# A change to a kernel

A Trainium2 kernel in Tile. Each change is traced through the code before it is run; then its result is given, and at the end why.

## The inputs

From the reference program:

~~~python
D_MODEL = 1024
BATCH = 1
SEQ = 1024
DEPTH = 1
PLE_DIM = 256
HEAD_DIM = 64
FOX_HEADS = 8
SB_HEADS = 8
FOX_WIDTH = FOX_HEADS * HEAD_DIM
SB_WIDTH = SB_HEADS * HEAD_DIM
D_FF = 2816
Q_BLOCK = 128
EPS = 1e-6
FORGET_BIAS_INIT = 2.0
IN_SIZES = (FOX_WIDTH, FOX_WIDTH, FOX_WIDTH, FOX_HEADS, SB_WIDTH, SB_WIDTH, SB_WIDTH, D_MODEL, D_MODEL)
IN_WIDTH = 3 * FOX_WIDTH + FOX_HEADS + 3 * SB_WIDTH + 2 * D_MODEL
kernel_name = "hybrid_fox_stickbreak_macaron_ple"
_drawn_inputs = setup_inputs
def setup_inputs(seed: int = 0) -> dict:
    key = jax.random.key(seed)
    ks = jax.random.split(key, 24)
    def w(k, shape, fan_in):
        return jax.random.normal(k, shape, jnp.float32) * (fan_in ** -0.5)
    def gain(k, shape):
        return 1.0 + 0.05 * jax.random.normal(k, shape, jnp.float32)
    L = DEPTH
    return {
        "x": jax.random.normal(ks[0], (BATCH, SEQ, D_MODEL), jnp.float32),
        "p": jax.random.normal(ks[1], (DEPTH, BATCH, SEQ, PLE_DIM), jnp.float32),
        "ffn1_norm": gain(ks[2], (L, D_MODEL)),
        "ffn1_w_gate": w(ks[3], (L, D_MODEL, D_FF), D_MODEL),
        "ffn1_w_up": w(ks[4], (L, D_MODEL, D_FF), D_MODEL),
        "ffn1_w_down": w(ks[5], (L, D_FF, D_MODEL), D_FF),
        "mix_norm": gain(ks[6], (L, D_MODEL)),
        "w_in": w(ks[7], (L, D_MODEL, IN_WIDTH), D_MODEL),
        "forget_bias": FORGET_BIAS_INIT + 0.1 * jax.random.normal(ks[8], (L, FOX_HEADS), jnp.float32),
        "q_norm": gain(ks[9], (L, HEAD_DIM)),
        "k_norm": gain(ks[10], (L, HEAD_DIM)),
        "w_branch_fox": w(ks[11], (L, FOX_WIDTH, D_MODEL), FOX_WIDTH),
        "w_branch_sb": w(ks[12], (L, SB_WIDTH, D_MODEL), SB_WIDTH),
        "w_out": w(ks[13], (L, D_MODEL, D_MODEL), D_MODEL),
        "ffn2_norm": gain(ks[14], (L, D_MODEL)),
        "ffn2_w_gate": w(ks[15], (L, D_MODEL, D_FF), D_MODEL),
        "ffn2_w_up": w(ks[16], (L, D_MODEL, D_FF), D_MODEL),
        "ffn2_w_down": w(ks[17], (L, D_FF, D_MODEL), D_FF),
        "ple_norm": gain(ks[18], (L, D_MODEL)),
        "w_ple_gate": w(ks[19], (L, D_MODEL, D_MODEL), D_MODEL),
        "w_ple_proj": w(ks[20], (L, PLE_DIM, D_MODEL), PLE_DIM),
    }
def setup_inputs(seed=0):
    import zlib
    import numpy as np
    out = dict(_drawn_inputs(seed))
    spreads = {}
    factors = {'ffn1_norm': 2.688,
     'forget_bias': 33.536,
     'q_norm': 7.221,
     'k_norm': 7.121,
     'ffn2_norm': 3.37,
     'ple_norm': 56.208}
    for name, (base, spread) in spreads.items():
        noise = np.random.default_rng([zlib.crc32(name.encode()), seed]).standard_normal(out[name].shape)
        drawn = base * np.exp(spread * noise) if base else spread * noise
        out[name] = __import__('jax').numpy.asarray(drawn.astype(out[name].dtype))
    for name, factor in factors.items():
        out[name] = (out[name] * factor).astype(out[name].dtype)
    return out
~~~

## The kernel

This version passes the check below.

~~~python
from contextlib import ExitStack
import concourse.bass as bass
import concourse.tile as tile
from concourse import mybir
from concourse._compat import with_exitstack
from concourse.masks import make_identity
F32 = mybir.dt.float32
F32R = mybir.dt.float32r
BF16 = mybir.dt.bfloat16
AF = mybir.ActivationFunctionType
ALU = mybir.AluOpType
AX = mybir.AxisListType
P = 128
S = 1024
D = 1024
FF = 2816
KD = D // P
NT = S // P
HD = 64
NH = 8
EPS = 1e-6
BIG = 1e30
BUFS = {"X": 2, "H": 4, "RAW": 2, "WH": 3, "WL": 3, "T": 4, "GF": 2, "RN": 2,
        "Q": 2, "KH": 2, "KL": 2, "Y": 2, "PT": 3}
FQ, FK, FV, FL, SQ, SK, SV, GFOX, GSB = 0, 512, 1024, 1536, 1544, 2056, 2568, 3080, 4104
@with_exitstack
def tile_hybrid_decoder_layer(
    ctx: ExitStack,
    tc: tile.TileContext,
    x, p, ffn1_norm, ffn1_w_gate, ffn1_w_up, ffn1_w_down, mix_norm, w_in, forget_bias,
    q_norm, k_norm, w_branch_fox, w_branch_sb, w_out, ffn2_norm, ffn2_w_gate, ffn2_w_up,
    ffn2_w_down, ple_norm, w_ple_gate, w_ple_proj, out,
):
    nc = tc.nc
    cp = ctx.enter_context(tc.tile_pool(name="const", bufs=1))
    st = ctx.enter_context(tc.tile_pool(name="stats", bufs=4))
    sb = ctx.enter_context(tc.tile_pool(name="sb", bufs=2))
    pp = ctx.enter_context(tc.tile_pool(name="pp", bufs=2, space=bass.MemoryType.PSUM))
    dp = ctx.enter_context(tc.tile_pool(name="dram", bufs=1, space=bass.MemoryType.DRAM))
    uid = [0]
    def nm(s):
        uid[0] += 1
        return f"{s}_{uid[0]}"
    def slot(tag, shape, dt=F32):
        return sb.tile(shape, dt, tag=tag, bufs=BUFS[tag], name=nm(tag))
    def stat(shape, tag, bufs=4):
        return st.tile(shape, F32, tag=tag, bufs=bufs, name=nm(tag))
    def psS():
        return pp.tile([P, 2, 512], F32, tag="S", bufs=2, name=nm("psS"))
    def ps1():
        return pp.tile([P, 512], F32, tag="ps", bufs=4, name=nm("ps"))
    def f(ap):
        return ap.bitcast(F32)
    def split(hi, lo, src, eng_hi, eng_lo):
        if eng_hi is nc.scalar:
            nc.scalar.copy(hi, src)
        else:
            eng_hi.tensor_copy(hi, src)
        eng_lo.tensor_sub(lo, src, f(hi))
    def wload(pieces, nk, n, hi_tag="WH", lo_tag="WL", eng_hi=nc.scalar):
        raw = slot("RAW", [P, nk, n])
        c = 0
        for src in pieces:
            w = src.shape[-1]
            nc.sync.dma_start(raw[:, :, c:c + w], src)
            c += w
        hi = slot(hi_tag, [P, nk, n], F32R)
        lo = slot(lo_tag, [P, nk, n], F32R)
        split(hi[:], lo[:], raw[:], eng_hi, nc.gpsimd)
        return hi, lo
    def kp(w):
        return w.rearrange("(k p) n -> p k n", p=P)
    identf = cp.tile([P, P], F32, name="identf")
    make_identity(nc, identf[:])
    identb = cp.tile([P, P], BF16, name="identb")
    nc.vector.tensor_copy(identb[:], identf[:])
    mask_fox = cp.tile([P, P], BF16, name="mask_fox")
    mask_sb = cp.tile([P, P], BF16, name="mask_sb")
    for m, base in ((mask_fox, 0), (mask_sb, -1)):
        nc.gpsimd.memset(m[:], 0.0)
        nc.gpsimd.affine_select(m[:], m[:], [[-1, P]], ALU.is_ge, -BIG, base=base, channel_multiplier=1)
    gqk = cp.tile([P, 2, HD], F32, name="gqk")
    nc.sync.dma_start(gqk[:, 0, :], q_norm[0].partition_broadcast(P))
    nc.sync.dma_start(gqk[:, 1, :], k_norm[0].partition_broadcast(P))
    nc.vector.tensor_scalar(gqk[:, 0, :], gqk[:, 0, :], HD ** -0.5, None, ALU.mult)
    mhalf = cp.tile([P, 16], F32, name="mhalf")
    nc.vector.memset(mhalf[:], -0.5)
    xd = dp.tile([S, D], F32, name="x_mid")
    pd = dp.tile([S, D], F32, name="p_proj")
    yd = dp.tile([8, P, S], F32, name="y_pairs")
    gd = dp.tile([16, P, S], F32, name="gates")
    fd = dp.tile([NH, S], F32, name="forget_sums")
    def norm_half(X, gain, half, load=None):
        gB = slot("PT", [P, D])
        if load is not None:
            load(0)
        nc.sync.dma_start(gB[:], gain.partition_broadcast(P))
        hi = slot("H", [P, KD, 512], F32R)
        lo = slot("H", [P, KD, 512], F32R)
        for t in range(4):
            if load is not None and t:
                load(t)
        for t in range(4):
            xt = X[half][:, t, :]
            h = slot("PT", [P, D])
            ss = stat([P, 1], "ss")
            rs = stat([P, 1], "rs")
            nc.scalar.activation(h[:], xt, AF.Square, accum_out=ss[:])
            nc.vector.tensor_scalar(ss[:], ss[:], 1.0 / D, EPS, ALU.mult, ALU.add)
            nc.gpsimd.tensor_tensor(rs[:], ss[:], mhalf[:, 0:1], ALU.pow)
            nc.vector.scalar_tensor_tensor(h[:], xt, rs[:], gB[:], ALU.mult, ALU.mult)
            for b in range(2):
                ps = ps1()
                for c in range(4):
                    k = 4 * b + c
                    nc.tensor.transpose(ps[:, c * P:(c + 1) * P], h[:, k * P:(k + 1) * P], identf[:])
                dst = (slice(None), slice(4 * b, 4 * b + 4), slice(t * P, (t + 1) * P))
                split(hi[dst], lo[dst], ps[:].rearrange("p (c t) -> p c t", c=4), nc.scalar, nc.vector)
        return hi, lo
    def ffn(X, hT, wg, wu, wd, next_gain, second_half=None):
        nxt = []
        NC = FF // 256
        for c in range(NC):
            edge = c in (0, NC - 1)
            acts, wds, gu = [None] * 2, [None] * 2, [None] * 2
            def prepare(j):
                fs = slice((2 * c + j) * P, (2 * c + j + 1) * P)
                tg = (("T", "GF"), ("T", "RN")) if edge and j else (("WH", "WL"), ("WH", "WL"))
                gu[j] = [wload([kp(w[0])[:, :, fs]], KD, P, *tg[i]) for i, w in enumerate((wg, wu))]
                acts[j] = (slot(("Q", "KH")[j], [P, S], F32R), slot(("KL", "Y")[j], [P, S], F32R))
            def hidden(j, half):
                h = hT[half]
                ps = psS()
                for s, w in enumerate(gu[j]):
                    n = 0
                    for a, b in ((0, 0), (0, 1), (1, 0)):
                        for k in range(KD):
                            nc.tensor.matmul(ps[:, s, :], w[a][:, k, :], h[b][:, k, :], start=(n == 0), stop=(n == 23))
                            n += 1
                sg = slot("PT", [P, 512])
                nc.scalar.activation(sg[:], ps[:, 0, :], AF.Silu)
                nc.vector.tensor_mul(sg[:], sg[:], ps[:, 1, :])
                cs = slice(half * 512, half * 512 + 512)
                split(acts[j][0][:, cs], acts[j][1][:, cs], sg[:], nc.scalar, nc.vector)
            def load_down(j):
                raw = slot("RAW", [P, D])
                nc.sync.dma_start(raw[:], wd[0, (2 * c + j) * P:(2 * c + j + 1) * P, :])
                whi = slot("T", [P, D], F32R)
                wlo = slot(("GF", "RN")[j], [P, D], F32R)
                split(whi[:], wlo[:], raw[:], nc.scalar, nc.gpsimd)
                wds[j] = (whi, wlo)
            def down(half):
                for t in range(4 * half, 4 * half + 4):
                    for d in range(2):
                        ds_ = slice(d * 512, d * 512 + 512)
                        ps = ps1()
                        n = 0
                        for j in range(2):
                            for a, b in ((0, 0), (0, 1), (1, 0)):
                                nc.tensor.matmul(ps[:], acts[j][a][:, t * P:(t + 1) * P], wds[j][b][:, ds_], start=(n == 0), stop=(n == 5))
                                n += 1
                        xs = X[t // 4][:, t % 4, ds_]
                        nc.vector.scalar_tensor_tensor(xs, ps[:], 0.5, xs, ALU.mult, ALU.add)
            if edge:
                prepare(0)
                hidden(0, 0)
                prepare(1)
                hidden(1, 0)
                if c == 0 and second_half is not None:
                    hT.append(second_half())
                load_down(0)
                load_down(1)
                if c == NC - 1:
                    down(0)
                    nxt.append(norm_half(X, next_gain, 0))
                hidden(0, 1)
                hidden(1, 1)
                if c == 0:
                    down(0)
                down(1)
                if c == NC - 1:
                    nxt.append(norm_half(X, next_gain, 1))
            else:
                for j in range(2):
                    prepare(j)
                    hidden(j, 0)
                    hidden(j, 1)
                    load_down(j)
                down(0)
                down(1)
        return nxt
    def wload_nat(w, cols, tags=(("WH", "WL"), ("WH", "WL")), eng_hi=nc.scalar):
        n = sum(b - a for a, b in cols)
        return [wload([kp(w)[:, 4 * kh:4 * kh + 4, a:b] for a, b in cols], 4, n, *tags[kh], eng_hi=eng_hi) for kh in range(2)]
    def nat_mm(ps, st_of, w, n):
        i = 0
        for a, b in ((0, 0), (1, 0), (0, 1)):
            for k in range(KD):
                nc.tensor.matmul(ps[:, :n], st_of(a, k), w[k // 4][b][:, k % 4, :n], start=(i == 0), stop=(i == 23))
                i += 1
    def h_tok(hT, t):
        return lambda a, k: hT[t // 4][a][:, k, (t % 4) * P:(t % 4 + 1) * P]
    ALT = (("T", "GF"), ("T", "RN"))
    X = [slot("X", [P, 4, D]) for _ in range(2)]
    def load_x(t):
        nc.sync.dma_start(X[t // 4][:, t % 4, :], x[0, t * P:(t + 1) * P, :])
    praw = [slot("Y", [P, 4, 256]) for _ in range(2)]
    for g in range(2):
        nc.sync.dma_start(praw[g][:], p[0, 0, g * 512:(g + 1) * 512, :].rearrange("(t q) n -> q t n", q=P))
    load_x(0)
    wp = []
    for k in range(2):
        raw = slot("RAW", [P, D])
        nc.sync.dma_start(raw[:], w_ple_proj[0, k * P:(k + 1) * P, :])
        hi, lo = slot("T", [P, D], F32R), slot("KL", [P, D], F32R)
        split(hi[:], lo[:], raw[:], nc.scalar, nc.gpsimd)
        wp.append((hi, lo))
    pT = [(slot("Q", [P, S], F32R), slot("KH", [P, S], F32R)) for _ in range(2)]
    for k in range(2):
        for g in range(2):
            ps = ps1()
            for t in range(4):
                nc.tensor.transpose(ps[:, t * P:(t + 1) * P], praw[g][:, t, k * P:(k + 1) * P], identf[:])
            cs = slice(g * 512, g * 512 + 512)
            split(pT[k][0][:, cs], pT[k][1][:, cs], ps[:], nc.scalar, nc.vector)
    hT = [norm_half(X, ffn1_norm[0], 0, lambda t: load_x(t) if t else None)]
    for t in range(4, NT):
        load_x(t)
    for t in range(NT):
        o = slot(("GF", "RN")[t % 2], [P, 2, 512])
        for d in range(2):
            ps = ps1()
            n = 0
            for a, b in ((0, 0), (1, 0), (0, 1)):
                for k in range(2):
                    nc.tensor.matmul(ps[:], pT[k][a][:, t * P:(t + 1) * P], wp[k][b][:, d * 512:(d + 1) * 512], start=(n == 0), stop=(n == 5))
                    n += 1
            if d:
                nc.vector.tensor_copy(o[:, d, :], ps[:])
            else:
                nc.scalar.copy(o[:, d, :], ps[:])
        nc.sync.dma_start(pd[t * P:(t + 1) * P, :], o[:].rearrange("p a b -> p (a b)"))
    hT = ffn(X, hT, ffn1_w_gate, ffn1_w_up, ffn1_w_down, mix_norm[0], lambda: norm_half(X, ffn1_norm[0], 1))
    for t in range(NT):
        nc.sync.dma_start(xd[t * P:(t + 1) * P, :], X[t // 4][:, t % 4, :])
    win = w_in[0]
    lfs = cp.tile([P, NT, NH], F32, name="log_f")
    def v_units(col, extra, cell, eng_hi=nc.scalar):
        n = 256 + extra
        cell["v"] = slot("X", [P, NT, 4, P], F32R)
        w = wload_nat(win, [(col, col + n)], eng_hi=eng_hi)
        def unit(t):
            ps = ps1()
            nat_mm(ps, h_tok(hT, t), w, n)
            v2 = cell["v"]
            src = ps[:, :256].rearrange("p (h d) -> p h d", h=4)
            split(v2[:, t, :, 0:HD], v2[:, t, :, HD:P], src, nc.scalar, nc.vector)
            if extra:
                nc.vector.tensor_copy(lfs[:, t, :], ps[:, 256:264])
        return [lambda t=t: unit(t) for t in range(NT)]
    def fox_qk_units(pair, cell, tags=(("WH", "WL"), ("WH", "WL"))):
        w = wload_nat(win, [(FQ + pair * P, FQ + pair * P + P), (FK + pair * P, FK + pair * P + P)], tags)
        cell["n"] = [slot("RN", [P, 4, 2, 2, HD]) for _ in range(2)]
        cell["ss"] = [stat([P, 4, 4], "qkss", 4) for _ in range(2)]
        def unit(t):
            half, q = divmod(t, 4)
            ps = ps1()
            nat_mm(ps, h_tok(hT, t), w, 256)
            N = cell["n"][half]
            src = ps[:, :256].rearrange("p (s h d) -> p s h d", s=2, h=2)
            sq = slot("PT", [P, 256])
            nc.scalar.activation(sq[:].rearrange("p (h s d) -> p s h d", s=2, h=2), src, AF.Square)
            nc.vector.tensor_mul(N[:, q].rearrange("p h s d -> p s h d"), src, gqk[:].unsqueeze(2).broadcast_to([P, 2, 2, HD]))
            nc.vector.reduce_sum(cell["ss"][half][:, q, :], sq[:].rearrange("p (g d) -> p g d", g=4), axis=AX.X)
            if q == 3:
                ss = cell["ss"][half][:].rearrange("p a b -> p (a b)")
                nc.vector.tensor_scalar(ss, ss, 1.0 / HD, EPS, ALU.mult, ALU.add)
                nc.gpsimd.tensor_tensor(ss, ss, mhalf[:], ALU.pow)
                nv = N[:].rearrange("p a h s d -> p (a h s) d")
                nc.gpsimd.tensor_mul(nv, nv, ss.unsqueeze(2).broadcast_to([P, 16, HD]))
        return [lambda t=t: unit(t) for t in range(NT)]
    def new_stacks():
        return slot("Q", [P, S], F32R), slot("KH", [P, S], F32R), slot("KL", [P, S], F32R)
    def fill_stacks(stacks, ps, cs):
        Q, KH, KL = stacks
        a, b = slice(0, HD), slice(HD, P)
        nc.scalar.copy(Q[a, cs], ps[a, :])
        nc.scalar.copy(KH[b, cs], ps[b, :])
        nc.scalar.copy(KH[a, cs], ps[b, :])
        nc.vector.tensor_sub(Q[b, cs], ps[a, :], f(Q[a, cs]))
        nc.vector.tensor_sub(KL[b, cs], ps[b, :], f(KH[b, cs]))
        nc.vector.tensor_sub(KL[a, cs], ps[b, :], f(KH[b, cs]))
    def fox_stack_units(cell, hh, out_cell):
        def unit(half):
            if half == 0:
                out_cell["st"] = new_stacks()
            cs = slice(half * 512, half * 512 + 512)
            N = cell["n"][half]
            ps = ps1()
            for q in range(4):
                nc.tensor.transpose(ps[:, q * P:(q + 1) * P], N[:, q, hh].rearrange("p s d -> p (s d)"), identf[:])
            fill_stacks(out_cell["st"], ps, cs)
        return [lambda: unit(0), lambda: unit(1)]
    def sb_stack_units(head, out_cell):
        c0 = head * HD
        def unit(half):
            if half == 0:
                out_cell["w"] = wload([kp(win)[:, :, SQ + c0:SQ + c0 + HD], kp(win)[:, :, SK + c0:SK + c0 + HD]], KD, P, eng_hi=nc.vector)
                out_cell["st"] = new_stacks()
            w = out_cell["w"]
            cs = slice(half * 512, half * 512 + 512)
            ps = ps1()
            n = 0
            for a, b in ((0, 0), (0, 1), (1, 0)):
                for k in range(KD):
                    nc.tensor.matmul(ps[:], w[a][:, k, :], hT[half][b][:, k, :], start=(n == 0), stop=(n == 23))
                    n += 1
            fill_stacks(out_cell["st"], ps, cs)
        return [lambda: unit(0), lambda: unit(1)]
    def g_units(m):
        cell = {}
        def unit(half):
            if half == 0:
                cell["w"] = wload([kp(win)[:, :, GFOX + m * P:GFOX + m * P + P]], KD, P, eng_hi=nc.vector)
            w = cell["w"]
            ps = ps1()
            n = 0
            for a, b in ((0, 0), (0, 1), (1, 0)):
                for k in range(KD):
                    nc.tensor.matmul(ps[:], w[a][:, k, :], hT[half][b][:, k, :], start=(n == 0), stop=(n == 23))
                    n += 1
            g = slot("PT", [P, 512])
            nc.vector.tensor_copy(g[:], ps[:])
            nc.sync.dma_start(gd[m, :, half * 512:half * 512 + 512], g[:])
        return [lambda: unit(0), lambda: unit(1)]
    def forget_sums():
        tri = slot("PT", [P, P])
        ones = slot("PT", [P, P])
        nc.gpsimd.memset(ones[:], 1.0)
        nc.gpsimd.affine_select(tri[:], ones[:], [[1, P]], ALU.is_ge, 0.0, base=0, channel_multiplier=-1)
        bB = stat([P, NH], "fbias", 1)
        nc.sync.dma_start(bB[:], forget_bias[0].partition_broadcast(P))
        n = NT * NH
        wk = slot("PT", [P, 6, n])
        y = lfs[:]
        nc.vector.tensor_add(y, y, bB[:].unsqueeze(1).broadcast_to([P, NT, NH]))
        y = lfs[:].rearrange("p a b -> p (a b)")
        e, d, s, s2, acc = (wk[:, i, :] for i in range(5))
        nc.scalar.activation(e, y, AF.Abs)
        nc.scalar.activation(e, e, AF.Exp, scale=-1.0)
        nc.vector.tensor_scalar(d, e, 2.0, None, ALU.add)
        nc.vector.reciprocal(d, d)
        nc.vector.tensor_mul(s, e, d)
        nc.vector.tensor_mul(s2, s, s)
        nc.vector.tensor_scalar(acc, s2, 2.0 / 17, 2.0 / 15, ALU.mult, ALU.add)
        for i in range(6, -1, -1):
            nc.vector.tensor_mul(acc, acc, s2)
            nc.vector.tensor_scalar(acc, acc, 2.0 / (2 * i + 1), None, ALU.add)
        nc.vector.tensor_mul(acc, acc, s)
        nc.vector.scalar_tensor_tensor(y, y, 0.0, acc, ALU.min, ALU.subtract)
        ps = psS()
        run = wk[:, 5, :].rearrange("p (a b) -> p a b", a=NT)
        nc.vector.tensor_copy(run[:, 0, :], lfs[:, 0, :])
        for i in range(1, NT):
            nc.vector.tensor_add(run[:, i, :], run[:, i - 1, :], lfs[:, i, :])
        for i in range(NT):
            o = ps[0:NH, i // 4, (i % 4) * P:(i % 4 + 1) * P]
            if i:
                nc.tensor.matmul(o, run[:, i - 1, :], ones[:], start=True, stop=False)
            nc.tensor.matmul(o, lfs[:, i, :], tri[:], start=(i == 0), stop=True)
        fs = slot("PT", [NH, 2, 512])
        nc.scalar.activation(fs[:], ps[0:NH], AF.Copy, scale=-1.0)
        nc.sync.dma_start(fd[:], fs[:].rearrange("p a b -> p (a b)"))
    def seg(n):
        return (1, n) if n <= 512 else (2, n // 2)
    def scores(step):
        step["pr"] = []
        Q, KH, KL = step["st"]["st"]
        fox = step["fox"]
        for i in (2 * step["c"], 2 * step["c"] + 1):
            n = (i + 1) * P
            na, w = seg(n)
            ps = psS()
            for a in range(na):
                o = ps[:, a, :w]
                q = Q[:, i * P:(i + 1) * P]
                nc.tensor.matmul(o, q, KH[:, a * w:(a + 1) * w], start=True, stop=False)
                if a == na - 1:
                    nc.tensor.matmul(ps[:, a, w - P:w], identb[:], (mask_fox if fox else mask_sb)[:], start=False, stop=False)
                nc.tensor.matmul(o, q, KL[:, a * w:(a + 1) * w], start=False, stop=True)
            sv = ps[:, 0:na, 0:w]
            T = slot("T", [P, S])
            def v3(t):
                return t[:, :n].rearrange("p (a b) -> p a b", a=na)
            if fox:
                m = stat([P, 1], "m")
                l = stat([P, 1], "l")
                nc.vector.tensor_tensor_reduce(v3(T), v3(step["fb"]["t"]), sv, -1.0, 3e38, ALU.add, ALU.min, m[:])
                nc.scalar.activation(T[:, :n], T[:, :n], AF.Exp, bias=m[:], scale=-1.0, accum_out=l[:])
                nc.vector.reciprocal(l[:], l[:])
                nc.gpsimd.tensor_mul(T[:, :n], T[:, :n], l[:].broadcast_to([P, n]))
            else:
                G = slot("GF", [P, S])
                R = slot("RN", [P, S])
                nc.scalar.activation(v3(G), sv, AF.Sigmoid, scale=-(HD ** -0.5))
                nc.scalar.activation(v3(T), sv, AF.Sigmoid, scale=HD ** -0.5)
                nc.gpsimd.memset(R[:, n - 1:n], 1.0)
                nc.vector.tensor_tensor_scan(R[:, 0:n - 1][:, ::-1], G[:, 1:n][:, ::-1], G[:, 1:n][:, ::-1], 1.0, ALU.mult, ALU.bypass)
                nc.gpsimd.tensor_mul(T[:, :n], T[:, :n], R[:, :n])
            step["pr"].append(T)
    def apply(step):
        c = step["c"]
        v2 = step["v"]["v"]
        hd = step["head"] % 4
        av = ps1()
        order = []
        for kpair in range(c, -1, -1):
            width = 512 if kpair < c else 384
            ps = ps1()
            for kb in (2 * kpair, 2 * kpair + 1):
                for j in range(2):
                    if kb == 2 * c + 1 and j == 0:
                        continue
                    col = (kb % 2) * 256 + (j * P if kb < 2 * c + 1 else 0)
                    nc.tensor.transpose(ps[:, col:col + P], step["pr"][j][:, kb * P:(kb + 1) * P], identf[:])
            pt = slot("PT", [P, 2, 512], F32R)
            split(pt[:, 0, :width], pt[:, 1, :width], ps[:, :width], nc.scalar, nc.vector)
            mm = []
            for kb in (2 * kpair, 2 * kpair + 1):
                for b in range(2):
                    c0 = (kb % 2) * 256
                    if kb < 2 * c + 1:
                        mm.append((av[:, 0:256], v2[:, kb, hd, :], pt[:, b, c0:c0 + 256]))
                    else:
                        mm.append((av[:, P:256], v2[:, kb, hd, :], pt[:, b, c0:c0 + P]))
            if kpair == c:
                mm = [mm[0], mm[2], mm[3], mm[1]]
            for i, (o, lh, r) in enumerate(mm):
                nc.tensor.matmul(o, lh, r, start=(kpair == c and i == 0), stop=(kpair == 0 and i == 3))
        Y = step["y"]
        hh = step["head"] % 2
        ys = Y["t"][hh * HD:(hh + 1) * HD, c * 256:(c + 1) * 256]
        nc.scalar.copy(ys, av[HD:P, :256])
        nc.vector.tensor_add(ys, av[0:HD, :256], ys)
        if hh == 1 and c == 3 and step["last"] is False:
            nc.sync.dma_start(yd[Y["idx"]], Y["t"][:])
    def attention():
        fox_pairs = [2, 3, 0, 1]
        vf1, vf0, vs0, vs1 = {}, {}, {}, {}
        qk = [{} for _ in range(4)]
        u1 = v_units(FV + 256, NH, vf1)
        u2 = fox_qk_units(fox_pairs[0], qk[0], ALT)
        for u in u1[:4] + u2[:4] + u1[4:] + u2[4:]:
            u()
        forget_sums()
        stacks = [{} for _ in range(16)]
        for u in fox_stack_units(qk[0], 0, stacks[0]):
            u()
        gs = [g_units(m) for m in range(16)]
        for u in gs[0] + gs[1]:
            u()
        fill = [[] for _ in range(16)]
        def late(fn, *a):
            cell = []
            def first():
                cell.extend(fn(*a))
                cell[0]()
            return [first] + [lambda i=i: cell[i]() for i in range(1, NT)]
        def fst(h):
            return fox_stack_units(qk[h // 2], h % 2, stacks[h])
        def sst(h):
            return sb_stack_units(h - 8, stacks[h])
        uv0, us0, us1 = late(v_units, FV, 0, vf0), late(v_units, SV, 0, vs0), late(v_units, SV + 256, 0, vs1)
        uq = [None] + [late(fox_qk_units, fox_pairs[i], qk[i]) for i in range(1, 4)]
        fill[0] = fst(1) + uq[1]
        fill[1] = uv0 + fst(2)
        fill[2] = fst(3) + gs[2] + uq[2][:4]
        fill[3] = uq[2][4:] + fst(4) + gs[3]
        fill[4] = fst(5) + uq[3]
        fill[5] = fst(6) + us0
        fill[6] = fst(7) + gs[4] + gs[5]
        fill[7] = gs[6] + sst(8) + gs[7][:1]
        fill[8] = gs[7][1:] + us1 + sst(9)
        fill[9] = sst(10) + gs[8] + gs[9]
        fill[10] = sst(11) + gs[10]
        fill[11] = sst(12) + gs[11]
        fill[12] = sst(13) + gs[12]
        fill[13] = sst(14) + gs[13] + gs[14]
        fill[14] = sst(15) + gs[15]
        fbs = [{} for _ in range(8)]
        def load_fb(h):
            if h < 8:
                head = fox_pairs[h // 2] * 2 + h % 2
                fbs[h]["t"] = slot("GF", [P, S])
                nc.sync.dma_start(fbs[h]["t"][:], fd[head].partition_broadcast(P))
        load_fb(0)
        ys = {}
        prev = None
        for h in range(16):
            fox = h < 8
            if h % 2 == 0:
                idx = fox_pairs[h // 2] if fox else 4 + (h - 8) // 2
                ys[h // 2] = {"t": slot("Y", [P, S]), "idx": idx}
            head = ys[h // 2]["idx"] % 4 * 2 + h % 2
            v = (vf1, vf0, vs0, vs1)[h // 4]
            load_fb(h + 1)
            nf = len(fill[h])
            done = 0
            for c in range(4):
                if h == 15 and c == 1:
                    load_y(range(7))
                step = {"fox": fox, "c": c, "head": head, "st": stacks[h], "v": v, "y": ys[h // 2], "last": h == 15}
                if fox:
                    step["fb"] = fbs[h]
                scores(step)
                upto = (nf * (c + 1)) // 4
                mid = (done + upto + 1) // 2
                for u in fill[h][done:mid]:
                    u()
                if prev is not None:
                    apply(prev)
                for u in fill[h][mid:upto]:
                    u()
                done = upto
                prev = step
        apply(prev)
        yt = ys[7]["t"]
        for half in range(2):
            cs = slice(half * 512, half * 512 + 512)
            split(yT[1][0][:, 3, cs], yT[1][1][:, 3, cs], yt[:, cs], nc.scalar, nc.vector)
    yT = []
    def load_y(pairs):
        for g in range(2):
            yT.append((slot("H", [P, 4, S], F32R), slot("H", [P, 4, S], F32R)))
        for i in pairs:
            hi, lo = yT[i // 4]
            raw = slot("RAW", [P, S])
            nc.sync.dma_start(raw[:], yd[i])
            split(hi[:, i % 4, :], lo[:, i % 4, :], raw[:], nc.scalar, nc.vector)
    attention()
    mg = []
    for m in range(KD):
        ms = slice(m * P, (m + 1) * P)
        raw = slot("RAW", [P, KD, P])
        nc.sync.dma_start(raw[:, 0:4, :], kp(w_branch_fox[0])[:, :, ms])
        nc.sync.dma_start(raw[:, 4:8, :], kp(w_branch_sb[0])[:, :, ms])
        whi = slot("WH", [P, KD, P], F32R)
        wlo = slot("WL", [P, KD, P], F32R)
        split(whi[:], wlo[:], raw[:], nc.scalar, nc.gpsimd)
        w = (whi, wlo)
        hi = slot(("Q", "KH", "T", "T")[m % 4], [P, S], F32R)
        lo = slot(("KL", "Y", "GF", "RN")[m % 4], [P, S], F32R)
        mg.append((hi, lo))
        for half in range(2):
            cs = slice(half * 512, half * 512 + 512)
            ps = psS()
            for g in range(2):
                n = 0
                for k in range(4):
                    for a, b in ((0, 0), (0, 1), (1, 0)):
                        nc.tensor.matmul(ps[:, g, :], w[a][:, 4 * g + k, :], yT[g][b][:, k, cs], start=(n == 0), stop=(n == 11))
                        n += 1
            gt = slot("PT", [P, 2, 512])
            nc.sync.dma_start(gt[:, 0, :], gd[m, :, cs])
            nc.sync.dma_start(gt[:, 1, :], gd[KD + m, :, cs])
            nc.scalar.activation(gt[:], gt[:], AF.Sigmoid)
            nc.vector.tensor_mul(gt[:], gt[:], ps[:])
            nc.vector.tensor_add(gt[:, 0, :], gt[:, 0, :], gt[:, 1, :])
            split(hi[:, cs], lo[:, cs], gt[:, 0, :], nc.scalar, nc.vector)
    X = [slot("X", [P, 4, D]) for _ in range(2)]
    for t in range(NT):
        nc.sync.dma_start(X[t // 4][:, t % 4, :], xd[t * P:(t + 1) * P, :])
    hT = []
    for half in range(2):
        for qd in range(4):
            w = wload_nat(w_out[0], [(qd * 256, qd * 256 + 256)])
            for t in range(4 * half, 4 * half + 4):
                ps = ps1()
                i = 0
                for k in range(KD):
                    for a, b in ((0, 0), (1, 0), (0, 1)):
                        nc.tensor.matmul(ps[:, :256], mg[k][a][:, t * P:(t + 1) * P], w[k // 4][b][:, k % 4, :], start=(i == 0), stop=(i == 23))
                        i += 1
                xs = X[t // 4][:, t % 4, qd * 256:qd * 256 + 256]
                nc.vector.tensor_add(xs, ps[:, :256], xs)
        if half == 0:
            hT.append(norm_half(X, ffn2_norm[0], 0))
    hT = ffn(X, hT, ffn2_w_gate, ffn2_w_up, ffn2_w_down, ple_norm[0], lambda: norm_half(X, ffn2_norm[0], 1))
    for q2 in range(2):
        w = [wload_nat(w_ple_gate[0], [((2 * q2 + i) * 256, (2 * q2 + i) * 256 + 256)], (ALT if i else (("WH", "WL"), ("WH", "WL")))) for i in range(2)]
        pj = []
        for g in range(2):
            t_ = slot("KL", [P, 4, 256]), slot("Y", [P, 4, 256])
            for i in range(2):
                qd = 2 * q2 + i
                nc.sync.dma_start(t_[i][:], pd[g * 512:(g + 1) * 512, qd * 256:qd * 256 + 256].rearrange("(t q) n -> q t n", q=P))
            pj.append(t_)
        for g in range(2):
            for i in range(2):
                qd = 2 * q2 + i
                cs = slice(qd * 256, qd * 256 + 256)
                for t in range(4 * g, 4 * g + 4):
                    ps = ps1()
                    nat_mm(ps, h_tok(hT, t), w[i], 256)
                    o = slot("PT", [P, 256])
                    nc.scalar.activation(o[:], ps[:, :256], AF.Sigmoid)
                    nc.vector.tensor_mul(o[:], o[:], pj[g][i][:, t % 4, :])
                    nc.vector.tensor_add(o[:], o[:], X[g][:, t % 4, cs])
                    nc.sync.dma_start(out[0, t * P:(t + 1) * P, cs], o[:])
_INS = ["x", "p", "ffn1_norm", "ffn1_w_gate", "ffn1_w_up", "ffn1_w_down", "mix_norm", "w_in",
        "forget_bias", "q_norm", "k_norm", "w_branch_fox", "w_branch_sb", "w_out", "ffn2_norm",
        "ffn2_w_gate", "ffn2_w_up", "ffn2_w_down", "ple_norm", "w_ple_gate", "w_ple_proj"]
_OUTS = [((1, 1024, 1024), "float32")]
def kernel(**inputs):
    import numpy as _np
    import concourse.bacc as _bacc
    import concourse.tile as _tile
    from concourse import mybir as _mybir
    from concourse.bass_utils import run_bass_kernel_spmd as _run
    nc = _bacc.Bacc("TRN2", target_bir_lowering=False, num_devices=1)
    arrays, args = {}, []
    for name in _INS:
        a = _np.ascontiguousarray(inputs[name])
        arrays[f"in_{name}_dram"] = a
        args.append(nc.dram_tensor(f"in_{name}_dram", a.shape, _mybir.dt.from_np(a.dtype), kind="ExternalInput").ap())
    for i, (shape, dtype) in enumerate(_OUTS):
        dt = _mybir.dt.from_np(_np.dtype(dtype))
        args.append(nc.dram_tensor(f"out_{i}_dram", shape, dt, kind="ExternalOutput").ap())
    with _tile.TileContext(nc) as tc:
        tile_hybrid_decoder_layer(tc, *args)
    r = _run(nc, [arrays], core_ids=[0])
    got = tuple(r.results[0][f"out_{i}_dram"] for i in range(len(_OUTS)))
    return got[0]
~~~

## The check

Each version is built for the chip and then run in the instruction-level simulator with its race detector on. The run must end, and the outputs must be finite and agree with the reference within bounds. A version can fail by a data race, a semaphore race, a deadlock, NaN or inf, wrong values, a read of memory that it has not written, or a refusal by the build. The simulator fills memory that was never written with NaN and refuses most reads of bytes that still belong to an earlier tile. Tile gives a tile its slot at its first write; tiles of one tag take their slots in the order in which the code first writes them, while other ready work may be reordered; a deadlock over slots is found when the kernel is built. The race detector takes semaphore waits and drains, with what follows from them, as order. Queue order serves between TensorE's matmuls and transposes, except in the row-tile case below; on another engine it does not order a compute instruction's write after an earlier compute instruction's read, whatever the distance. It also counts as data races, when nothing orders them, two engines on one PSUM bank and 32-partition quadrant, reads included; two matmuls from different row tiles of one tiling mode into one bank and quadrant; and two Pool instructions in which different Q7 cores both read or both write the same 16 partitions, the cores being counted from each operand's start partition. A wait on an engine's compute instruction covers its earlier compute instructions. Most reads of SBUF or PSUM bytes last written under another tensor's name are refused, padding included.

## Change 1, to the kernel above

~~~diff
--- before.py
+++ after.py
@@ -20,6 +20,8 @@
 NH = 8
 EPS = 1e-6
 BIG = 1e30
+AHEAD = 500
+RING = ("pt", "av", "pf", "pt")
 BUFS = {"X": 2, "H": 4, "RAW": 2, "WH": 3, "WL": 3, "T": 4, "GF": 2, "RN": 2,
         "Q": 2, "KH": 2, "KL": 2, "Y": 2, "PT": 3}
 FQ, FK, FV, FL, SQ, SK, SV, GFOX, GSB = 0, 512, 1024, 1536, 1544, 2056, 2568, 3080, 4104
@@ -47,8 +49,12 @@
         return st.tile(shape, F32, tag=tag, bufs=bufs, name=nm(tag))
     def psS():
         return pp.tile([P, 2, 512], F32, tag="S", bufs=2, name=nm("psS"))
-    def ps1():
-        return pp.tile([P, 512], F32, tag="ps", bufs=4, name=nm("ps"))
+    ring = [0]
+    def ps1(tag=None):
+        if tag is None:
+            tag = RING[ring[0] % 4]
+            ring[0] += 1
+        return pp.tile([P, 512], F32, tag=tag, bufs=RING.count(tag), name=nm("ps"))
     def f(ap):
         return ap.bitcast(F32)
     def split(hi, lo, src, eng_hi, eng_lo):
@@ -250,7 +256,7 @@
         cell["v"] = slot("X", [P, NT, 4, P], F32R)
         w = wload_nat(win, [(col, col + n)], eng_hi=eng_hi)
         def unit(t):
-            ps = ps1()
+            ps = ps1("pf")
             nat_mm(ps, h_tok(hT, t), w, n)
             v2 = cell["v"]
             src = ps[:, :256].rearrange("p (h d) -> p h d", h=4)
@@ -264,7 +270,7 @@
         cell["ss"] = [stat([P, 4, 4], "qkss", 4) for _ in range(2)]
         def unit(t):
             half, q = divmod(t, 4)
-            ps = ps1()
+            ps = ps1("pf")
             nat_mm(ps, h_tok(hT, t), w, 256)
             N = cell["n"][half]
             src = ps[:, :256].rearrange("p (s h d) -> p s h d", s=2, h=2)
@@ -296,7 +302,7 @@
                 out_cell["st"] = new_stacks()
             cs = slice(half * 512, half * 512 + 512)
             N = cell["n"][half]
-            ps = ps1()
+            ps = ps1("pf")
             for q in range(4):
                 nc.tensor.transpose(ps[:, q * P:(q + 1) * P], N[:, q, hh].rearrange("p s d -> p (s d)"), identf[:])
             fill_stacks(out_cell["st"], ps, cs)
@@ -309,7 +315,7 @@
                 out_cell["st"] = new_stacks()
             w = out_cell["w"]
             cs = slice(half * 512, half * 512 + 512)
-            ps = ps1()
+            ps = ps1("pf")
             n = 0
             for a, b in ((0, 0), (0, 1), (1, 0)):
                 for k in range(KD):
@@ -323,7 +329,7 @@
             if half == 0:
                 cell["w"] = wload([kp(win)[:, :, GFOX + m * P:GFOX + m * P + P]], KD, P, eng_hi=nc.vector)
             w = cell["w"]
-            ps = ps1()
+            ps = ps1("pf")
             n = 0
             for a, b in ((0, 0), (0, 1), (1, 0)):
                 for k in range(KD):
@@ -412,11 +418,11 @@
         c = step["c"]
         v2 = step["v"]["v"]
         hd = step["head"] % 4
-        av = ps1()
+        av = ps1("av")
         order = []
         for kpair in range(c, -1, -1):
             width = 512 if kpair < c else 384
-            ps = ps1()
+            ps = ps1("pt")
             for kb in (2 * kpair, 2 * kpair + 1):
                 for j in range(2):
                     if kb == 2 * c + 1 and j == 0:
@@ -512,18 +518,21 @@
                 step = {"fox": fox, "c": c, "head": head, "st": stacks[h], "v": v, "y": ys[h // 2], "last": h == 15}
                 if fox:
                     step["fb"] = fbs[h]
-                scores(step)
+                with tc.high_priority(offset=AHEAD):
+                    scores(step)
                 upto = (nf * (c + 1)) // 4
                 mid = (done + upto + 1) // 2
                 for u in fill[h][done:mid]:
                     u()
                 if prev is not None:
-                    apply(prev)
+                    with tc.high_priority(offset=AHEAD):
+                        apply(prev)
                 for u in fill[h][mid:upto]:
                     u()
                 done = upto
                 prev = step
-        apply(prev)
+        with tc.high_priority(offset=AHEAD):
+            apply(prev)
         yt = ys[7]["t"]
         for half in range(2):
             cs = slice(half * 512, half * 512 + 512)
~~~

### Trace

1. The diff, hunk by hunk.
- Constants: `AHEAD = 500`, `RING = ("pt", "av", "pf", "pt")`.
- `ps1`: tag "ps" with 4 slots becomes tags "pt" (`RING.count` = 2), "av" (1) and "pf" (1). An untagged call cycles through RING. The shape stays `[P, 512]` fp32.
- `v_units`, `fox_qk_units`, `fox_stack_units`, `sb_stack_units`, `g_units`: the PSUM tile goes to "pf".
- `apply`: `av` goes to "av", the transpose tile to "pt".
- `attention`: `scores(step)`, `apply(prev)` and the final `apply(prev)` are traced under `tc.high_priority(offset=AHEAD)`.
- No instruction, operand, index or explicit semaphore is added or removed.

2. PSUM space. A `[P, 512]` fp32 tile is 2048 bytes per partition, one bank. Tag "S" holds 2 slots × 2 banks = 4 banks. The new tags hold 2 + 1 + 1 = 4 banks. The total is 8 × 2048 = 16384 bytes, equal to the 8 banks of 2 KiB given in the Trainium skill, "PSUM — Partial Sum Buffer". It fits with nothing spare. Every call for one tag passes the same `bufs`, because it comes from `RING.count(tag)`.

3. Untagged calls before attention. The p transposes make calls 0 to 3: pt, av, pf, pt. `norm_half` makes 8 calls, the `pd` loop 16, and each `down` 8. In each case the tile is written by matmuls or transposes, then read by `split`, a copy or `scalar_tensor_tensor`, all traced before the next `ps1()`. Call 5 takes "av" after call 1's `split` into `pT[0]`, whose Q and KH tiles each take one of two slots. The tag sequence has period 4, so each tile waits on the release of a tile about four calls earlier. Calls 3 and 4 are both pt, so call 4 waits on call 0. No function holds two ring tiles open at once.

4. Untagged calls after attention. The `w_out` loop, `norm_half`, `ffn` and the PLE loop share the same shape of use: one tile, written, read, released. All calls inside attention are tagged, so the ring counter does not move there. The first later call can wait on an attention tile, whose readers come earlier in the code.

5. "pf" with one slot. Can a "pf" tile need a release that itself needs the next "pf" tile? In `v_units.unit(t)` the `split` into `v2` and the `lfs` copy end the tile's life. The first write of `v2` needs an "X" slot. For `uv0` in `fill[1]`, the X tiles are X0, X1, vf1 and then vf0; X0 and X1 were released by the `xd` stores. `us0` in `fill[5]` needs vf1's slot, last read by `apply` of head 3, c=3, traced at h=4, c=0. `us1` in `fill[8]` has nf = 1 + 8 + 2 = 11, at c=0 upto = 2 and mid = 1. So `gs[7][1]` runs before `apply(prev)` of head 7, and `us1`'s first unit after it; vf0's last reader is traced earlier. Each release needed lies before its waiter in the code.

6. Stacks through "pf". `fill_stacks` writes Q, KH and KL, 2 slots each. `fst(h+1)` in `fill[h]` needs the slots of stack h−1, released by `scores` of head h−1 at c=3, traced earlier. In `fox_qk_units` the RN tiles of `uq[1]` (`fill[0]`) need `qk[0]`'s two tiles. Those are released by `fst(1)`, which stands first in `fill[0]`, and the single "pf" slot serves its units in code order. `sq` takes "PT" (3 slots), whose earlier tiles have earlier readers.

7. "av" with one slot, by hand. For c=0, kpair=0, width is 384. `mm[0]` writes `av[:, 0:256]` with start=True, and the others add. For c=3, kpair runs 3, 2, 1, 0: four "pt" tiles pass through 2 slots while `av` stays open. Each is freed by `split(pt[:, 0, :width], pt[:, 1, :width], ps[:, :width], ...)`, which needs only an SBUF "PT" slot. `av` is freed by `nc.scalar.copy(ys, av[HD:P, :256])` and `tensor_add`. The next `apply` reuses the same bank, and its start=True matmul clears the bits there before overwriting columns 0:256. Only columns 0:256 are read. The transpose tile is read to `:width`: for kpair=c, kb=2c writes 0:256 and kb=2c+1, j=1 writes 256:384, so no stale byte is read.

8. Bank conflicts on reuse. The scalar copy reads partitions 64:128 of `av` and the vector add reads 0:64, which are different quadrants, and the add also waits on `ys`. The next tile's matmul gets the bank only after the release that depends on both readers. In `fill_stacks` ScalarE and VectorE share quadrants of one tile, and Tile's bank tracker serializes such pairs whatever the order chosen.

9. Priority and slot cycles. Can a raised instruction take a slot that lower-priority earlier work needs? Shared tags are the risk:
- "PT": `apply`'s `pt` against `sq` and `g`.
- "GF": `scores` against `load_fb`.
- "RN": `R` against the qk tiles.
- "S": `scores` against `forget_sums`.

Tiles of one tag are first written in code order, so a raised `pt` cannot pass an earlier `g`. The cross-tag waits that remain are those of steps 5 to 7, and all point backwards in the code. At h=8, c=0, `scores` takes T tiles while `apply(prev)` still holds two: 2 + 2 = 4 slots, matching `"T": 4`. Its G tile needs fbs[6]'s slot and the second needs fbs[7]'s; both were released by earlier `scores`, or by the first G's scan.

10. First-write order against allocation order. Y tiles are allocated at even h and first written in `apply` one step later. `load_y` at h=15, c=1 needs the H slots of `hT`, last read in `fill[14]`. Neither order depends on priority.

11. Priority and data. `fd`, `yd` and `gd` are pool tiles, so `load_fb` after the `fd` store and `load_y` after the `yd` stores carry tracked dependencies. `stat` tags "m" and "l" keep 4 slots. In the score tile, the start, mask and stop matmuls write the same tile and keep their write order. The definition of `tc.high_priority` is not printed, and the Trainium skill does not say what it does; it is read here as a change of scheduling priority only.

12. Weighing. Space fits exactly, no operand changed, and no slot wait points forwards in the code. No fault is certain. The possible ones are a slot cycle from the raised priority, then a refusal of the new call. The riskiest new access is the start=True matmul into the single "av" bank, which is closed by the release after `nc.vector.tensor_add(ys, av[0:HD, :256], ys)`. The version should pass.

Verdict before the run: it passes the check (chance of passing: 80 in 100).

### Result

The version deadlocked.

~~~text
DeadlockException: Deadlock detected!
Tile RAW_801_6075 (needed by I-6076, InstDMACopy from kernel.py::71) is waiting for a slot of tag 'RAW' of pool 'sb' (bufs=2); all of that tag's slots are held by RAW_734_5665, RAW_798_6069.
Tile WH_735_5668 (needed by I-5670, InstTensorCopy from kernel.py::62) is waiting for a slot of tag 'WH' of pool 'sb' (bufs=3); all of that tag's slots are held by WH_694_5462, WH_701_5524, WH_732_5661.
Tile ps_676_5287 (needed by I-5288, InstMatmult from kernel.py::205) is waiting for a slot of tag 'pf' of pool 'pp' (bufs=1); all of that tag's slots are held by ps_674_5258.
Tile RN_655_4912 (needed by I-5285, InstTensorTensor from kernel.py::279) is waiting for a slot of tag 'RN' of pool 'sb' (bufs=2); all of that tag's slots are held by RN_653_4908, RN_654_4911.
If the tiles on a line above must be live at the same time, raise bufs= for their tag or give some of them another tag.
  line 638, in kernel: with _tile.TileContext(nc) as tc:
~~~

## Trying a fix

`RN_653` is the low weight half of `u2 = fox_qk_units(fox_pairs[0], qk[0], ALT)`; `RN_654` and `RN_655` are its two `N` tiles. That is three tiles in two RN slots. `u2[4]` holds `ps_674` in the only "pf" slot until its `tensor_mul` writes `RN_655`. `RN_653` is released only after the matmuls of `u2[7]`, and `RN_654` after the later stack units, yet `ps_676` of `u2[5]` waits for "pf". Four "ps" slots let all four products finish first; `ps = ps1("pf")` removed that. The RAW and WH lines are work held up behind it. A repair must free RN by `u2[4]`. "WL" has three slots and `u1` takes two, so moving the low half there keeps every bank assignment.

~~~diff
--- before.py
+++ after.py
@@ -456,5 +456,5 @@
         qk = [{} for _ in range(4)]
         u1 = v_units(FV + 256, NH, vf1)
-        u2 = fox_qk_units(fox_pairs[0], qk[0], ALT)
+        u2 = fox_qk_units(fox_pairs[0], qk[0], (("T", "GF"), ("T", "WL")))
         for u in u1[:4] + u2[:4] + u1[4:] + u2[4:]:
             u()
~~~

RN then holds only the two `N` tiles, so each `u2` unit can release "pf" before the next. WL holds three tiles in three slots; `gs[0]` needs one that `u1` released earlier in the code. The low tile is `[P, 4, 256]`, below the `[P, 4, 264]` already in that tag, so SBUF does not grow. Later `uq` units use WH and WL with RN freed by the preceding `fst`. A fault hidden behind the raised priority remains possible but looks unlikely. Chance of passing: 89 in 100.

The patched version passed the check.

The run confirms that moving the low weight half to "WL" removes the deadlock, in the check only; the patched version was not run on a chip. It cures the fault and keeps every tag of the change. It adds one wait: the low half of `gs[0]` now needs a "WL" slot that `u1` must release first. "A repair must free RN by `u2[4]`" is too strong: four PSUM slots, as before, also break the cycle.

## Why change 1 failed

The deciding rule is in the message: tiles that must be live together need enough `bufs` for their tag or another tag. The passing kernel had the same three RN tiles in two slots. It was protected by `tag="ps", bufs=4`, exactly the PSUM tiles of units 4 to 7. With `"pf"` at one slot no schedule satisfies the waits, and the cycle lies before any `high_priority` block.

On a chip. The build stops while the instructions are being ordered, so no program exists and nothing reaches a chip.

The trace in hindsight. Step 6 stopped short at a sentence that is true in itself: "In `fox_qk_units` the RN tiles of `uq[1]` (`fill[0]`) need `qk[0]`'s two tiles." It began at the second call. No step ran the opening loop `u1[:4] + u2[:4] + u1[4:] + u2[4:]`, and none expanded `ALT`, which, with `"RN": 2`, shows the third RN tile.

Step 5 asked the right question, "Can a "pf" tile need a release that itself needs the next "pf" tile?", but tested it on `v_units` alone.

Step 9's "all point backwards in the code" and step 12's "no slot wait points forwards in the code" are false: unit 4 waits on unit 7. Step 12 also tied a possible cycle to the raised priority, while the cycle is certain on every schedule and comes from the slot count. The patched version passes with the raised priority in place. The slot counts in steps 2 and 7 hold.

To carry over. When a change cuts the slots of a PSUM tag, list for every call site, tag arguments expanded, the SBUF tiles that its evacuation first writes. Check whether such a tile's slot is freed only by later users of the same PSUM tag, and count how many PSUM tiles that keeps open.
